# A change to a kernel

A Trainium2 kernel in Tile. Each change is traced through the code before it is run; then its result is given, and at the end why.

## The inputs

From the reference program:

~~~python
D_MODEL = 1024
BATCH = 1
SEQ = 256
DEPTH = 2
CHUNK = 64
EPS = 1e-6
ROPE_BASE = 10000.0
RET_HEADS = 4
RET_DIM = 128
RET_VDIM = 128
ATT_HEADS = 8
ATT_DIM = 64
ATT_LEFT_CHUNKS = 8
REL_CLIP = 128
REL_SIZE = CHUNK - 1 + REL_CLIP + 1
SB_HEADS = 16
SB_DIM = 64
SB_BLOCK = 128
N_EXPERTS = 16
N_GROUPS = 4
TOP_K = 2
D_EXPERT = 512
N_EVEN = (DEPTH + 1) // 2
N_ODD = DEPTH // 2
RET_W = RET_HEADS * RET_DIM
RET_VW = RET_HEADS * RET_VDIM
ATT_W = ATT_HEADS * ATT_DIM
EVEN_IN = 2 * RET_W + 2 * RET_VW + 3 * ATT_W
EVEN_MIX = RET_VW + ATT_W
EVEN_SPLITS = (RET_W, 2 * RET_W, 2 * RET_W + RET_VW, 2 * RET_W + 2 * RET_VW,
               2 * RET_W + 2 * RET_VW + ATT_W, 2 * RET_W + 2 * RET_VW + 2 * ATT_W)
SB_W = SB_HEADS * SB_DIM
ODD_IN = 3 * SB_W
HEAD_DIM = 64
ROPE_DIM = HEAD_DIM // 4
ROPE_THETA = 500000.0
Q_BLOCK = 128
FOX_HEADS = D_MODEL // (2 * HEAD_DIM)
NSA_HEADS = D_MODEL // (2 * HEAD_DIM)
NSA_KV_GROUPS = 2
NSA_HPG = NSA_HEADS // NSA_KV_GROUPS
def setup_inputs(seed=0):
    out = dict(first_inputs(seed))
    for name, value in second_inputs(seed + 1).items():
        if name != "x":
            out[name + "_2"] = value
    return out
def setup_inputs(seed=0):
    import zlib
    import numpy as np
    out = dict(_drawn_inputs(seed))
    spreads = {}
    factors = {'att_q_norm_g': 8.0,
     'att_k_norm_g': 3.837,
     'ev_cmp_pos_k_2': 29.431,
     'ev_cmp_pos_v_2': 4.089,
     'od_lambda_2': 8.0,
     'od_subln_g_2': 64.0,
     'att_rel_bias': 3.241}
    for name, (base, spread) in spreads.items():
        noise = np.random.default_rng([zlib.crc32(name.encode()), seed]).standard_normal(out[name].shape)
        drawn = base * np.exp(spread * noise) if base else spread * noise
        out[name] = __import__('jax').numpy.asarray(drawn.astype(out[name].dtype))
    for name, factor in factors.items():
        out[name] = (out[name] * factor).astype(out[name].dtype)
    return out
~~~

## The kernel

This version passes the check below. Parts that the changes do not touch are left out, as marked.

~~~python
import math
from collections import deque
from contextlib import ExitStack, contextmanager
import numpy as np
import concourse.bass as bass
import concourse.tile as tile
from concourse import mybir
from concourse._compat import with_exitstack
F32 = mybir.dt.float32
F32R = mybir.dt.float32r
BF16 = mybir.dt.bfloat16
I32 = mybir.dt.int32
# ... lines 13 to 17 left out
P = 128
D = 1024
S = 256
KD = 8
# ... lines 22 to 29 left out
FIRST = 2
# ... lines 31 to 56 left out
def shape_constants():
# ... lines 58 to 63 left out
    keep, ko = _pack([
# ... lines 65 to 67 left out
        ("before", np.tile(np.concatenate([np.arange(4)[None, :] > np.arange(4)[:, None],
                                           np.arange(4)[None, :] < np.arange(4)[:, None]], axis=1).reshape(1, 32), (P, 1))),
# ... lines 70 to 72 left out
        ("slots", np.tile(np.arange(1, 257), (P, 1))),
# ... lines 74 to 87 left out
    t = np.arange(S)
# ... lines 89 to 106 left out
    return {"keep": keep, "masks": masks, "sums": sums, "first": first, "hot": np.ascontiguousarray(hot)}, ko, fo
class Net:
    def __init__(self, ctx, tc, I, C, ko, fo):
        self.tc, self.nc, self.I, self.C = tc, tc.nc, I, C
# ... lines 111 to 114 left out
        self.ring = en(tc.tile_pool(name="ring", bufs=RING))
        self.hl = en(tc.tile_pool(name="hl", bufs=HL))
        self.sp = en(tc.tile_pool(name="sp", bufs=2))
        self.htp = en(tc.tile_pool(name="ht", bufs=1))
# ... lines 119 to 124 left out
        self.stream, self.split_units, self.raws, self.live, self.hold = deque(), deque(), {}, 0, False
    @contextmanager
    def shared(self, name):
        with self.tc.tile_pool(name=name, bufs=SHARED, reuse_waits="tile") as self.xr:
# ... lines 129 to 132 left out
    def phase(self, name, ring=0, shared=False):
        tc = self.tc
        with ExitStack() as es:
            private = es.enter_context(tc.tile_pool(name=name, bufs=1, reuse_waits="tile"))
            if ring:
                extra = es.enter_context(tc.tile_pool(name=name + "_ring", bufs=ring, reuse_waits="tile"))
                self.turn = [self.ring] * RING + [extra] * ring
                if shared:
                    self.turn = [self.xr] * 2 + self.turn[:RING] + [self.xr] * (SHARED - 2) + [self.hl] * HL + \
                        [extra] * ring + [self.htp]
# ... lines 143 to 150 left out
    def bank(self, shape, name="bk", dt=F32):
# ... lines 152 to 156 left out
        elif len(shape) == 4:
# ... lines 158 to 179 left out
    def slot(self, shape):
        pool = self.turn[self.nload % len(self.turn)]
        self.nload += 1
        return pool.tile(shape, F32, tag="hTlo" if pool is self.htp else "w", name="w")
# ... lines 184 to 197 left out
    def plan_rows(self, W, ks=None):
# ... lines 199 to 208 left out
    def plan_out(self, W, order=None):
# ... lines 210 to 235 left out
        I = self.I
# ... lines 237 to 419 left out
    def hT_tiles(self):
        return (self.htp.tile([P, KD, S], F32R, tag="hThi", name="hThi"),
                self.htp.tile([P, KD, S], F32R, tag="hTlo", name="hTlo"))
# ... lines 423 to 431 left out
    def norm_cols(self, ps, hT, t, k0, A=None, B=None, both=False):
# ... lines 433 to 440 left out
        if B is None:
            f = self.sp.tile([P, 4, P], F32, tag="e1", name="hTf")
# ... lines 443 to 454 left out
        f = self.sp.tile([P, 4, P], F32, tag="e1", name="hTf")
# ... lines 456 to 503 left out
    def spread(self, ap, rs, scale=1.0):
        ps = self.bank([P, S], name="rsb")
# ... lines 506 to 508 left out
        R = ap.tile([P, S], F32, name="rsb")
# ... lines 510 to 533 left out
    def start(self):
        nc, I = self.nc, self.I
        self.kt = self.gp.tile([P, self.C["keep"].shape[1]], F32, name="kt")
# ... lines 537 to 552 left out
        cc = self.sp.tile([8, P], F32, tag="gt", name="cc")
        o, r, n = self.ko["inv2"]
        self.dma(cc, I["c"].rearrange("o (k p) -> (o k) p", p=P))
        self.dma(self.kt[:, 0:o + n], self.C["keep"][:, 0:o + n])
# ... lines 557 to 559 left out
    def biases(self):
        I = self.I
        v = self.sp.tile([P, P], F32, tag="e2", name="v1")
# ... lines 563 to 570 left out
    def vectors(self, ap):
        nc, I = self.nc, self.I
# ... lines 573 to 576 left out
        self.dma(self.kt[:, o:], self.C["keep"][:, o:])
# ... lines 578 to 598 left out
        mk = self.sp.tile([P, 4 * P], F32, tag="e2", name="mk")
# ... lines 600 to 621 left out
    def ada(self, n, aside=False):
        nc, I = self.nc, self.I
        for l, w, half in [self.ada_todo.popleft() for _ in range(n)]:
# ... lines 625 to 628 left out
            if aside:
                row = self.sp.tile([P, 512], F32, tag="gt", name="adarow")
            else:
                ps = self.bank([P, 512], name="ada")
            for r in range(2):
                raw = self.ada_raw.popleft() if self.ada_raw else self.ada_part(l, w, half, r)
                for j in range(4):
# ... lines 636 to 639 left out
                    elif r + j == 0:
# ... lines 641 to 644 left out
            if not aside:
                row = self.sp.tile([P, 512], F32, tag="gt", name="adarow")
# ... lines 647 to 676 left out
    def out_start(self, oT, W, ks, parts, order=None):
# ... lines 678 to 720 left out
    def add_gated(self, gate):
        nc = self.nc
        def done(t, ps):
            for c in range(2):
                tmp = self.sp.tile([P, 512], F32, tag="gt" if t else "e2", name="gt2")
# ... lines 726 to 730 left out
    def post_norm(self, ps, t, gbc, rs=None, out=None):
# ... lines 732 to 738 left out
        for c in range(2):
            tmp.append(self.sp.tile([P, 512], F32, tag="e2", name="gt2"))
# ... lines 741 to 782 left out
    def p_T(self, ap, p, bufs=2):
# ... lines 784 to 812 left out
    def rel_setup(self, ap):
        nc, I = self.nc, self.I
# ... lines 815 to 822 left out
        rbT = self.sp.tile([96, 2, 8], F32, tag="gt", name="rbT")
# ... lines 824 to 827 left out
        ext = self.sp.tile([8, 384], F32, tag="gt", name="rbE")
# ... lines 829 to 831 left out
    def mixer0(self):
        nc, I = self.nc, self.I
        W = I["even_w_in"][0]
        fo = self.fo
        with self.phase("m0") as ap:
            oT = ap.tile([P, KD, S], F32R, name="oTh"), ap.tile([P, KD, S], F32R, name="oTl")
# ... lines 838 to 874 left out
            def rotated(dst):
                def evac(t, ps):
                    v = ps.rearrange("p (h two d) -> p h two d", h=4, two=2)
                    t1 = self.sp.tile([P, 4, 2, 64], F32, tag="e1", name="e1")
                    t2 = self.sp.tile([P, 4, 2, 64], F32, tag="e2", name="e2")
# ... lines 880 to 893 left out
            def normed(i, g, scale):
                def evac(t, ps):
                    sq = self.sp.tile([P, 512], F32, tag="e1", name="e1")
# ... lines 897 to 902 left out
                    qn = self.sp.tile([P, 8, 64], F32, tag="e2", name="e2")
                    nc.vector.tensor_tensor(qn, ps.rearrange("p (h d) -> p h d", h=8),
                                            r.unsqueeze(2).to_broadcast([P, 8, 64]), op=ALU.mult)
                    if not att:
                        att["qk"] = self.sp.tile([P, 2, 4, S], F32, tag="xn", name="aqk", bufs=1)
# ... lines 908 to 969 left out
            for t in range(2):
                sq = self.sp.tile([P, 512], F32, tag="e1", name="e1")
# ... lines 972 to 975 left out
                g = self.sp.tile([P, 4, 128], F32, tag="e2", name="e2")
# ... lines 977 to 1003 left out
            def out(h):
# ... lines 1005 to 1007 left out
                o = self.bank([P, S], name="ao")
# ... lines 1009 to 1017 left out
    def router(self, l):
# ... lines 1019 to 1021 left out
        rwa = self.sp.tile([P, KD, NE], F32, tag="gt", name="rwa")
        self.rwp = self.sp.tile([P, KD, 2, NE], F32R, tag="e1", name="rwp")
# ... lines 1024 to 1027 left out
        rwb = self.sp.tile([P, KD, NE], F32, tag="gt", name="rwb")
# ... lines 1029 to 1033 left out
    def moe(self, l):
        nc, I, tc = self.nc, self.I, self.tc
# ... lines 1036 to 1038 left out
        with self.phase(f"moe{l}", MOE_RING, True) as mp:
# ... lines 1040 to 1046 left out
            kept = self.sp.tile([P, 4, 256], F32R, tag="gate", name="kept")
# ... lines 1048 to 1054 left out
            def logits(t):
# ... lines 1056 to 1060 left out
                lg[t] = self.sp.tile([2 * NE, P], F32, tag="gt", name="lg")
# ... lines 1062 to 1079 left out
            for t in range(2):
                scored(t)
            self.warm(WARM[2])
            nc.scalar.activation(sc, sc, AF.Sigmoid)
            parts(1)
            sel = mp.tile([P, 2, 16], F32, name="sel")
            V.tensor_tensor(sel, sc, rbias.unsqueeze(1).to_broadcast([P, 2, 16]), op=ALU.add)
            def rank(val, n, nm):
                c = self.sp.tile([P, n, 4, 8], F32, tag="gt", name=nm + "c")
                own = val.unsqueeze(3).to_broadcast([P, n, 4, 4])
                other = val.unsqueeze(2).to_broadcast([P, n, 4, 4])
                V.tensor_tensor(c[:, :, :, 0:4], other, own, op=ALU.is_gt)
                V.tensor_tensor(c[:, :, :, 4:8], other, own, op=ALU.is_ge)
                m = self.k("before").rearrange("p (a b) -> p a b", a=4).unsqueeze(1).to_broadcast([P, n, 4, 8])
                V.tensor_tensor(c, c, m, op=ALU.mult)
                r = mp.tile([P, n, 4], F32, name=nm + "r")
                V.tensor_reduce(r, c, axis=AX.X, op=ALU.add)
                return r
            sel4 = sel.rearrange("p t (g e) -> p (t g) e", e=4)
            pair = mp.tile([P, 8, 6], F32, name="pair")
            V.tensor_tensor(pair[:, :, 0:3], sel4[:, :, 0:3], sel4[:, :, 1:4], op=ALU.add)
            V.tensor_tensor(pair[:, :, 3:5], sel4[:, :, 0:2], sel4[:, :, 2:4], op=ALU.add)
            V.tensor_tensor(pair[:, :, 5:6], sel4[:, :, 0:1], sel4[:, :, 3:4], op=ALU.add)
            gs = mp.tile([P, 2, 4], F32, name="gs")
            V.tensor_reduce(gs.rearrange("p t g -> p (t g)"), pair, axis=AX.X, op=ALU.max)
            re = rank(sel4, 8, "e")
            rg = rank(gs, 2, "g")
            V.tensor_scalar(re, re, 1.5, None, op0=ALU.is_lt)
            pick = mp.tile([P, 2, 16], BF16, name="pick")
            V.scalar_tensor_tensor(pick.rearrange("p t (g e) -> p (t g) e", e=4),
                                   rg.rearrange("p t g -> p (t g)").unsqueeze(2).to_broadcast([P, 8, 4]), 0.5, re,
                                   op0=ALU.is_lt, op1=ALU.mult)
            pr = self.bank([P, 2, 16], name="pr")
            ones = self.b16["ones"]
            mm(pr[:, 0, :], self.b16["lexc"], pick[:, 0, :], start=True, stop=True)
            mm(pr[:, 1, :], ones, pick[:, 0, :], start=True, stop=False)
            mm(pr[:, 1, :], self.b16["lexc"], pick[:, 1, :], start=False, stop=True)
            rk = mp.tile([P, 2, 16], F32, name="rk")
            V.scalar_tensor_tensor(rk, pr, 1.0, pick, op0=ALU.add, op1=ALU.mult)
            pc = self.bank([1, 16], name="pc")
            mm(pc, ones[:, 0:1], pick[:, 0, :], start=True, stop=False)
            mm(pc, ones[:, 0:1], pick[:, 1, :], start=False, stop=True)
            self.warm(WARM[3])
            cnt = mp.tile([1, 8], F32, name="cnt")
            V.tensor_reduce(cnt, pc.rearrange("p (a b) -> p a b", b=2), axis=AX.X, op=ALU.max)
            for p in range(FIRST):
                V.tensor_tensor(cnt[:, 7:8], cnt[:, p:p + 1], cnt[:, 7:8], op=ALU.max)
            cnti = mp.tile([1, 8], I32, name="cnti")
            V.tensor_copy(cnti, cnt)
            cs = mp.tile([P, 2, 16], F32, name="cs")
            V.tensor_tensor(cs, sc, pick, op=ALU.mult)
            den = mp.tile([P, 2], F32, name="den")
            V.tensor_reduce(den, cs, axis=AX.X, op=ALU.add)
            V.reciprocal(den, den)
            V.tensor_tensor(cs, cs, den.unsqueeze(2).to_broadcast([P, 2, 16]), op=ALU.mult)
            ch = mp.tile([P, 2, 16], F32R, name="ch")
            cl = mp.tile([P, 2, 16], F32R, name="cl")
            self.split(cs, ch, cl)
            def hot(ps, c0, n):
                m, ohs = 2 * len(ps), []
                io = slots[:, c0:c0 + n].unsqueeze(1).to_broadcast([P, m, n])
                for t in range(2):
                    if m == 4:
                        oh = kept[:, t, :].rearrange("p (e s) -> p e s", e=m)
                    else:
                        oh = mp.tile([P, m, n], F32R, tag=f"oh{m}{t}", name="oh")
                    e = rk[:, t, 2 * ps[0]:2 * ps[0] + m].unsqueeze(2).to_broadcast([P, m, n])
                    V.tensor_tensor(oh, e, io, op=ALU.is_equal)
                    ohs.append(oh.rearrange("p e s -> p (e s)"))
                return ohs
            def gather(oh, hg, k0=0, k1=KD):
                n = hg.shape[2]
                per = min(512 // n, 4)
                for b0 in range(k0, k1, per):
                    ph = self.bank([P, per, n], name="ph")
                    for b in range(per):
                        for i, (t, xx) in enumerate(((0, xh), (0, xl), (1, xh), (1, xl))):
                            pin(mm(ph[:, b, :], xx[:, t, 128 * (b0 + b):128 * (b0 + b) + 128], oh[t],
                                   start=i == 0, stop=i == 3))
                    for b in range(per):
# ... lines 1160 to 1177 stand in the diff
                for i in range(P // m):
                    e = 2 * p + i % 2
                    nc.scalar.copy(ws[m * i:m * i + m, :], pw[m * i:m * i + m, e:e + 1])
                return Sm, ws
            def up(p, W):
                new = p % 2 == 0
                if new:
                    hg = self.sp.tile([P, KD, 256], F32, tag="xn", name="hg", bufs=1)
                    self.first = hot((p, p + 1), 0, 64), hg
                    gather(*self.first, 0, 4)
                oh, hg = self.first
                q = slice(128 * (p % 2), 128 * (p % 2) + 128)
                pg = self.bank([P, 512], name="pg")
                pu = self.bank([P, 512], name="pu")
                for w, pp in ((W[0], pg), (W[1], pu)):
                    for k in range(KD):
                        if new and w is W[0] and k == 4:
                            gather(oh, hg, 4, 8)
                        for j in range(2):
                            pin(mm(pp[64 * j:64 * j + 64, :], hg[:, k, q][:, 64 * j:64 * j + 64], w[j][k // 4][:, k % 4, :],
                                   start=k == 0, stop=k == KD - 1, tile_position=(0, 64 * j)))
                if self.pending:
                    self.pending()
                Sm, ws = places([oh[t][:, q] for t in range(2)], p, 0)
                hd = self.sp.tile([P, 512], F32, tag="e1", name="hd")
                nc.scalar.activation(hd, pg, AF.Silu)
                V.tensor_tensor(hd, hd, pu, op=ALU.mult)
                pt = self.bank([P, 4, P], name="hT")
                for k in range(4):
                    self.tr(pt[:, k, :], hd[:, 128 * k:128 * k + 128])
                hidT = self.sp.tile([P, 4, P], F32, tag="e2", name="hidT")
                V.tensor_copy(hidT, pt)
                return hidT, Sm, ws
            def scatter(py, t, c, Sm, eh, el):
                mm(py, Sm, eh, start=True, stop=False)
                mm(py, Sm, el, start=False, stop=True)
                xs = self.x[:, t, 512 * c:512 * c + 512]
                V.tensor_tensor(xs, xs, py, op=ALU.add)
            def down(W, hidT, Sm, ws, last=False):
                eo = self.htp.tile([P, 4, 512], F32R, tag="hThi", name="eo")
                po = [self.bank([P, 512], name="po") for c in range(2)]
                for k0 in (0, 2):
                    for c in range(2):
                        for k in range(k0, k0 + 2):
                            for j in range(2):
                                pin(mm(po[c][64 * j:64 * j + 64, :], hidT[:, k, 64 * j:64 * j + 64],
                                       W[2][j][k // 2][:, k % 2, 512 * c:512 * c + 512], start=k == 0, stop=k == 3,
                                       tile_position=(0, 64 * j)))
                eh, el = [eo[:, c, :] for c in range(2)], [eo[:, 2 + c, :] for c in range(2)]
                order = [(c, t) for c in range(2) for t in range(2)]
                def back(n=4):
                    for c, t in [order.pop(0) for i in range(n)]:
                        scatter(self.bank([P, 512], name="py"), t, c, Sm[:, 128 * t:128 * t + 128], eh[c], el[c])
                for c in range(2):
                    cs = slice(512 * c, 512 * c + 512)
                    of = self.sp.tile([P, 512], F32, tag="gt", name="of")
                    V.scalar_tensor_tensor(of, po[c], ws, gate[:, cs], op0=ALU.mult, op1=ALU.mult)
                    if last and c:
                        back(1)
                    nc.scalar.copy(eh[c], of)
                    lo = V.tensor_tensor(el[c], of, eh[c].bitcast(F32), op=ALU.subtract)
                    if last:
                        pin(lo)
                    if last and c == 0:
                        self.table("natural_log_exp_and_others")
                self.pending = back
                if last:
# ... lines 1245 to 1251 stand in the diff
                pp = self.bank([P, 512], name="pgu")
                for gu in ((0, 1),) if W else ((0,), (1,)):
                    w = W[:2] if W else [weights(src, 512, p, self.spare) if c in gu else None
                                         for c, src in enumerate(("exp_w_gate", "exp_w_up"))]
                    for k in range(KD):
                        for c in gu:
                            for j in range(2):
                                i = 2 * c + j
                                mm(pp[32 * i:32 * i + 32, :], hg[:, k, 32 * j:32 * j + 32], w[c][j][k // 4][:, k % 4, :],
                                   start=k == 0, stop=k == KD - 1, tile_position=(0, 32 * i))
# ... lines 1262 to 1268 stand in the diff
                for k in range(4):
                    self.tr(pt[:, k, :], hd[:, 128 * k:128 * k + 128])
# ... lines 1271 to 1277 stand in the diff
                    for i in range(4):
                        j, c = i % 2, i // 2
                        mm(po[32 * i:32 * i + 32, :], hidT[:, k, 32 * j:32 * j + 32],
                           w[j][k // 2][:, k % 2, 512 * c:512 * c + 512], start=k == 0, stop=k == 3,
                           tile_position=(0, 32 * i))
                of = self.sp.tile([P, 512], F32, tag="gt", name="of")
                for c in range(2):
# ... lines 1285 to 1295 stand in the diff
                    for t in range(2):
                        scatter(self.bank([P, 512], name="py"), t, c, Sm[h, 128 * t:128 * t + 128], eh[h, :], el[h, :])
            def rounds(p, r, W):
                if r < 7:
                    with tc.If(count > 32 + 32 * r):
                        if p == 7 and r == 1:
# ... lines 1302 to 1308 stand in the diff
            def weights(src, step, p, into=None):
                w = I[src][l, 2 * p], I[src][l, 2 * p + 1]
                n = w[0].shape[1]
                into = [t.rearrange("p (k n) -> p k n", n=n) for t in into or [self.slot([P, 2048]) for i in range(4)]]
                cut = [(j, k0) for k0 in range(0, w[0].shape[0], step) for j in range(2)]
                t = [self.fetch(raw, w[j][k0:k0 + step, :]) for raw, (j, k0) in zip(into, cut)]
# ... lines 1315 to 1335 stand in the diff
                    down(W, *own, True)
    def mixer1(self):
        nc, I = self.nc, self.I
        W = I["odd_w_in"][0]
        V, Sc = nc.vector, nc.scalar
        mm = nc.tensor.matmul
        with self.phase("m1", 1) as ap:
            oT = ap.tile([P, KD, S], F32R, name="oTh"), ap.tile([P, KD, S], F32R, name="oTl")
            hT = self.norm_T(self.x, *self.scale_shift(1, 0))
            part = {}
            nuinc = ap.tile([P, P], F32R, name="nuinc")
            nones = ap.tile([P, P], F32R, name="nones")
            def dense(g):
                qkv = self.room()[:, 0:1536].rearrange("p (i b s) -> p i b s", i=3, b=2)
                part[g] = qT, kT, v = [qkv[:, i] for i in range(3)]
                yield from self.lin_rows(hT, W[:, 2048 + 256 * g:2304 + 256 * g], lambda t, ps: self.copy(v[:, t, :], ps))
                yield from self.lin_cols(hT, W[:, 256 * g:256 * g + 256],
                                         lambda b, ps: Sc.activation(qT[:, b, :], ps, AF.Copy, scale=0.125))
                yield from self.lin_cols(hT, W[:, 1024 + 256 * g:1280 + 256 * g], lambda b, ps: self.copy(kT[:, b, :], ps))
            st = {}
            us = self.sp.tile([P, 5, 384], F32, tag="xn", name="us", bufs=1)
            def scores(i):
                if i % 4 == 0:
                    self.drain()
                    if i < 12:
                        self.todo.append(dense(i // 4 + 1))
                    else:
                        self.todo.append(self.out_start(oT, I["odd_w_out"][0], 6, [(0, 0), (0, 1), (1, 0)]))
                b, m = 64 * (i % 2), i % 4 // 2
                qT, kT, _ = part[i // 4]
                q, k = qT[b:b + 64, m, :], kT[b:b + 64, m, :]
                z = self.bank([P, 384], name="z")
                mm(z[:, 0:256], k[:, 0:128], q, start=True, stop=False)
                mm(z[:, 256:384], k[:, 128:256], q[:, 128:256], start=False, stop=False)
                self.add_mask(z, "stick")
                u = us[:, i % 5, :]
                V.tensor_scalar(u, z, 60.0, None, op0=ALU.min)
                Sc.activation(u, u, AF.Exp)
                Sc.activation(u, u, AF.Ln, bias=1.0)
                V.tensor_tensor(u, u, z, op=ALU.max)
                uh = ap.tile([P, 384], F32R, tag="uh", name="uh", bufs=2)
                ul = ap.tile([P, 384], F32R, tag="ul", name="ul", bufs=2)
                self.split(u, uh, ul)
                st[i] = z, uh, ul
            def sums(i):
                z, *uu = st[i]
                for u in uu:
                    mm(z[:, 0:256], nuinc, u[:, 0:256], start=False, stop=False, skip_group_check=True)
                    mm(z[:, 128:256], nones, u[:, 256:384], start=False, stop=False, skip_group_check=True)
                    mm(z[:, 256:384], nuinc, u[:, 256:384], start=False, stop=u is uu[1], skip_group_check=True)
                a = ap.tile([P, 384], F32, tag="a", name="a", bufs=2)
                Sc.activation(a, z, AF.Exp)
                st[i] = a
            def out(i):
                b, a = 64 * (i % 2), st[i]
                if i % 2 == 0:
                    st["o"] = self.bank([P, 256], name="so")
                o, v = st["o"], part[i // 4][2]
                vs = slice(64 * (i % 4), 64 * (i % 4) + 64)
                mm(o[b:b + 64, :], v[:, 0, vs], a[:, 0:256], start=True, stop=False, tile_position=(0, b))
                mm(o[b:b + 64, 128:256], v[:, 1, vs], a[:, 256:384], start=False, stop=True, tile_position=(0, b))
                if i % 2:
                    Sc.copy(oT[0][:, i // 2, :], o)
                    V.tensor_tensor(oT[1][:, i // 2, :], o, oT[0][:, i // 2, :].bitcast(F32), op=ALU.subtract)
                    self.ready = i // 2 + 1
            pin = self.tc.keep_in_program_order
            first = self.sp.tile([P, 2, P], F32, tag="e2", name="sums")
            pin(nc.gpsimd.dma_start(first, self.C["sums"][:, P:].rearrange("p (i q) -> p i q", i=2)))
            self.run(dense(0))
            self.flush()
            self.along(self.ada(8, True), ADA1)
            pin(V.tensor_copy(nones, first[:, 0, :]))
            pin(V.tensor_copy(nuinc, first[:, 1, :]))
            self.pipe(16, (scores, sums, out), 1.1)
            self.drain()
            self.settle()
            self.router(1)
            self.out_end(self.add_gated(self.gate[1, 2]), False)
    def rope_setup(self):
        nc = self.nc
        V = nc.vector
        with self.tc.tile_pool(name="rp", bufs=1) as rp:
# ... lines 1418 to 1447 left out
    def rope_rows(self, view, t, nh):
# ... lines 1449 to 1451 left out
        a = self.sp.tile([P, 4, nh, 8], F32, tag="e2", name="rope")
# ... lines 1453 to 1458 left out
    def mixer2(self):
        nc, I = self.nc, self.I
        V, Sc, G = nc.vector, nc.scalar, nc.gpsimd
        mm = nc.tensor.matmul
        W = I["ev_w_in_2"][0]
        with self.phase("m2") as ap:
# ... lines 1465 to 1473 left out
            nqT = ap.tile([P, 4, S], F32, name="nqT")
            kT2 = ap.tile([P, 2, S], F32, name="kT2")
# ... lines 1476 to 1479 left out
            fall = ap.tile([72, S], F32R, name="fall")
# ... lines 1481 to 1491 left out
            def dense(g):
                c0 = 256 * g
                if not fx:
                    fx["qk"] = self.sp.tile([P, 2, 4, S], F32, tag="xn", name="fqk", bufs=1)
# ... lines 1496 to 1510 left out
            def prepared(t):
# ... lines 1512 to 1515 left out
                qs = self.sp.tile([P, 4, 2, 64], F32, tag="gt", name="qs")
# ... lines 1517 to 1531 left out
            def forget():
# ... lines 1533 to 1542 left out
                pg = self.bank([72, S], name="fall")
# ... lines 1544 to 1549 left out
            def compressed():
# ... lines 1551 to 1557 left out
                pp = self.bank([P, 2, 16], name="posT")
                for i in range(2):
                    self.tr(pp[:, i, :], pos[:, i, :])
                V.tensor_copy(posT, pp)
                for i, (nm, c0) in enumerate((("k", 520), ("v", 648))):
# ... lines 1563 to 1568 left out
                    Y[nm] = self.sp.tile([P, 16, 2, 16], F32, tag="e1", name="Y")
# ... lines 1570 to 1581 left out
                for nm in "kv":
# ... lines 1583 to 1588 left out
                    part.append(self.sp.tile([P, P], F32, tag="e2", name="cpart"))
# ... lines 1590 to 1611 left out
                rep = self.sp.tile([P, 2, 4, 16], F32, tag="e2", name="rep")
# ... lines 1613 to 1639 left out
                pt = self.bank([P, S], name="csT")
# ... lines 1641 to 1655 left out
            def nout(i):
# ... lines 1657 to 1659 left out
                if br == 0:
                    cz["o"] = self.bank([P, S], name="no")
# ... lines 1662 to 1682 left out
            def out(h):
                if h % 2 == 0:
                    return
                o = self.bank([P, S], name="fo")
# ... lines 1687 to 1696 left out
            oT = ap.tile([P, KD, S], F32R, name="oTh"), ap.tile([P, KD, S], F32R, name="oTl")
# ... lines 1698 to 1705 left out
    def mixer3(self):
        nc, I = self.nc, self.I
        V, Sc, G = nc.vector, nc.scalar, nc.gpsimd
        mm = nc.tensor.matmul
        W = I["od_w_in_2"][0]
        lam_init = 0.8 - 0.6 * math.exp(-0.3 * 1)
        with self.phase("m3") as ap:
# ... lines 1713 to 1729 left out
            def dense(g):
                qT = ap.tile([P, 2, S], F32, tag="qT", name="qT", bufs=2)
                kT = ap.tile([P, 2, S], F32, tag="kT", name="kT", bufs=2)
                v = ap.tile([P, 2, 256], F32, tag="v", name="v", bufs=2)
                part[g] = qT, kT, v
                def rotated(dst, sc):
                    def evac(t, ps):
                        rows = self.sp.tile([P, 256], F32, tag="e1", name="e1")
# ... lines 1738 to 1774 left out
            def out(h):
# ... lines 1776 to 1785 left out
                def turn():
                    ps = self.bank([P, S], name="trr")
# ... lines 1788 to 1796 left out
            oT = ap.tile([P, KD, S], F32R, name="oTh"), ap.tile([P, KD, S], F32R, name="oTl")
# ... lines 1798 to 1819 left out
    def cross(self, l):
        nc, I = self.nc, self.I
        V, Sc = nc.vector, nc.scalar
        mm = nc.tensor.matmul
        with self.phase(f"ca{l}") as ap:
            kT, v = self.kv[:, 0], self.kv[:, 1]
            qT = ap.tile([P, 2, S], F32, name="qT")
            keys = self.memory_keys(l)
            hT, fs = self.norm_raw(ap, self.sand(l, 2),
                               (ap.tile([P, KD, S], F32R, name="hTh"), ap.tile([P, KD, S], F32R, name="hTl")),
                                   lambda t, hT: (next(keys), next(keys)))
            self.run(keys)
            oT = ap.tile([P, 2, S], F32R, name="oTh"), ap.tile([P, 2, S], F32R, name="oTl")
# ... lines 1833 to 1871 left out
            for t in range(2):
                oo = self.sp.tile([P, 512], F32, tag="e1", name="e1")
# ... lines 1874 to 1881 left out
    def ffn(self, l, out=None):
        nc, I = self.nc, self.I
        V, Sc = nc.vector, nc.scalar
        mm = nc.tensor.matmul
        with self.phase(f"ff{l}", 2) as ap:
# ... lines 1887 to 1907 left out
            fh = ap.tile([P, 2, S], F32R, name="fh")
            fl = ap.tile([P, 2, S], F32R, name="fl")
# ... lines 1910 to 1921 left out
            def up(f):
                pp = self.bank([P, 2, 256], name="pgu")
                for i, W in enumerate((wg, wu)):
                    wh, wl = self.unit(W)
                    for k in range(KD):
                        self.mm3(pp[:, i, :], (wh[:, k, :], wl[:, k, :]), (hi[:, k, :], lo[:, k, :]), k == 0, k == KD - 1)
                    self.free()
                g = ap.tile([P, 256], F32, tag="g", name="g", bufs=3)
                if not rsb:
                    rsb.append(self.spread(ap, rs))
                V.tensor_tensor(g, pp[:, 0, :], rsb[0], op=ALU.mult)
                Sc.activation(g, g, AF.Silu)
                V.tensor_tensor(g, g, pp[:, 1, :], op=ALU.mult)
                gh = ap.tile([P, 256], F32R, tag="gh", name="gh", bufs=6)
                gl = ap.tile([P, 256], F32R, tag="gl", name="gl", bufs=6)
                self.split(g, gh, gl)
                act[f] = gh, gl
            def down(f, t, cc=(0, 1)):
                if t == 0:
                    act[f] += self.unit(wd)
                gh, gl, wh, wl = act[f]
                ts = slice(128 * t, 128 * t + 128)
                for c in cc:
                    cs = slice(512 * c, 512 * c + 512)
                    self.mm3(y[t][c], (gh[:, ts], gl[:, ts]), (wh[:, 0, cs], wl[:, 0, cs]), f == 0, f == nf - 1,
                             f >= late)
                if t and 1 in cc:
                    self.free()
            late = nf - 4
            for f in range(2, nf + 1):
                if f == 2:
                    turned(0)
                if f < nf:
                    up(f)
                if f == 2:
                    turned(1)
                if f == nf:
                    down(late, 1)
                for d in ((0, 1) if f == 2 else (f - 1,)):
                    down(d, 0)
                    if d < late:
                        down(d, 1)
            self.post_norm(y[0], 0, gbc, (rs, rsd), out)
            self.hold = True
            for c in range(2):
                for f in range(late + 1, nf):
                    down(f, 1, (c,))
            self.post_norm(y[1], 1, gbc, (rs, rsd), out)
@with_exitstack
def tile_net(ctx, tc, I, C, ko, fo, out, stages=None):
    nc = tc.nc
    net = Net(ctx, tc, I, C, ko, fo)
    on = lambda s: stages is None or s in stages
# ... lines 1975 to 1992 left out
    with net.shared("x1"):
        if on("mix1"):
            net.mixer1()
        elif on("moe1"):
# ... lines 1997 to 2025 left out
    arrays, I = {}, {}
# ... lines 2027 to 2029 left out
        I[name] = nc.dram_tensor(f"in_{name}", a.shape, mybir.dt.from_np(a.dtype), kind="ExternalInput").ap()
# ... lines 2031 to 2040 left out
~~~

## The check

Each version is built for the chip and then run in the instruction-level simulator with its race detector on. The run must end, and the outputs must be finite and agree with the reference within bounds. A version can fail by a data race, a semaphore race, a deadlock, NaN or inf, wrong values, a read of memory that it has not written, or a refusal by the build. The simulator fills memory that was never written with NaN and refuses most reads of bytes that still belong to an earlier tile. Tile gives a tile its slot at its first write; tiles of one tag take their slots in the order in which the code first writes them, while other ready work may be reordered; a deadlock over slots is found when the kernel is built. The race detector takes semaphore waits and drains, with what follows from them, as order. Queue order serves between TensorE's matmuls and transposes, except in the row-tile case below; on another engine it does not order a compute instruction's write after an earlier compute instruction's read, whatever the distance. It also counts as data races, when nothing orders them, two engines on one PSUM bank and 32-partition quadrant, reads included; two matmuls from different row tiles of one tiling mode into one bank and quadrant; and two Pool instructions in which different Q7 cores both read or both write the same 16 partitions, the cores being counted from each operand's start partition. A wait on an engine's compute instruction covers its earlier compute instructions. Most reads of SBUF or PSUM bytes last written under another tensor's name are refused, padding included.

## Change 1, to the kernel above

~~~diff
--- before.py
+++ after.py
@@ -1160,18 +1160,18 @@
                         k = b0 + b
                         nc.scalar.activation(hg[:, k, :], ph[:, b, :], AF.Identity,
                                              scale=A[:, k:k + 1], bias=B[:, k:k + 1])
-            def places(oh, p, r, keep=True):
+            def places(oh, p, r):
                 pS = self.bank([P, 256], name="pS")
                 pw = self.bank([P, 16], name="pw")
                 for t in range(2):
                     self.tr(pS[:, 128 * t:128 * t + 128], oh[t].bitcast(F32))
                     mm(pw, oh[t], ch[:, t, :], start=t == 0, stop=False)
                     mm(pw, oh[t], cl[:, t, :], start=False, stop=t == 1)
-                if keep:
-                    Sm = kept[:, 3 if r else 2, :]
+                if not r:
+                    Sm = kept[:, 2, :]
                     ws = mp.tile([P, 1], F32, tag="ws", name="ws", bufs=3)
                 else:
-                    Sm = self.sp.tile([P, 256], F32R, tag="e1", name="Sma")
+                    Sm = self.sp.tile([P, 256], F32R, tag="e2", name="Sma")
                     ws = mp.tile([P, 1], F32, tag="wsa", name="wsa")
                 nc.scalar.copy(Sm, pS)
                 m = 32 if r else 64
@@ -1245,7 +1245,7 @@
                     back(3)
                     if l:
                         self.split_ahead(PRE)
-            def more_up(p, r, W, hidT, keep):
+            def more_up(p, r, W, hidT):
                 oh = hot((p,), 32 + 32 * r, 32)
                 hg = self.sp.tile([P, KD, 64], F32, tag="e1", name="hga")
                 gather(oh, hg)
@@ -1262,7 +1262,7 @@
                 twice = self.sp.tile([P, 2, 2, 64], F32R, tag="gt", name="ohd")
                 for t in range(2):
                     V.tensor_copy(twice[:, t], oh[t].unsqueeze(1).to_broadcast([P, 2, 64]))
-                Sm, ws = places([twice[:, t].rearrange("p c s -> p (c s)") for t in range(2)], p, r, keep)
+                Sm, ws = places([twice[:, t].rearrange("p c s -> p (c s)") for t in range(2)], p, r)
                 hd = self.sp.tile([P, 512], F32, tag="gt", name="hda")
                 nc.scalar.copy(hd, pp)
                 pt = self.bank([P, 4, P], name="hT")
@@ -1271,7 +1271,7 @@
                 nc.scalar.activation(hidT, pt[:, :, 0:64], AF.Silu)
                 V.tensor_tensor(hidT, hidT, pt[:, :, 64:128], op=ALU.mult)
                 return Sm, ws
-            def more_down(p, W, hidT, Sm, ws, own=False):
+            def more_down(p, W, hidT, Sm, ws):
                 po = self.bank([P, 512], name="po")
                 w = W[2] if W else weights("exp_w_down", 256, p, self.spare)
                 for k in range(4):
@@ -1285,11 +1285,7 @@
                     h = slice(64 * c, 64 * c + 64)
                     V.scalar_tensor_tensor(of[h, :], po[h, :], ws[h, :], gate[h, 512 * c:512 * c + 512], op0=ALU.mult,
                                            op1=ALU.mult)
-                if own:
-                    eh, el = (self.sp.tile([P, 512], F32R, tag="e1", name="eoa") for i in range(2))
-                else:
-                    eo = self.htp.tile([P, 4, 512], F32R, tag="hThi", name="eo")
-                    eh, el = eo[:, 0, :], eo[:, 1, :]
+                eh, el = (self.sp.tile([P, 512], F32R, tag="e1", name="eoa") for i in range(2))
                 self.split(of, eh, el)
                 for c in range(2):
                     h = slice(64 * c, 64 * c + 64)
@@ -1302,7 +1298,7 @@
                             self.spare = [self.slot([P, 2048]) for i in range(4)]
                         for pp, w in [(p, W)] + [(e, None) for e in range(FIRST if p == 7 else 0)]:
                             hidT = self.sp.tile([P, 4, 64], F32, tag="gt", name="hidTa")
-                            Sm, ws = more_up(pp, r, w, hidT, False)
+                            Sm, ws = more_up(pp, r, w, hidT)
                             more_down(pp, w, hidT, Sm, ws)
                         rounds(p, r + 1, W)
             engines = (mybir.EngineType.PE, mybir.EngineType.DVE, mybir.EngineType.Activation)
@@ -1315,21 +1311,20 @@
                 return t[0::2], t[1::2]
             for p in range(8):
                 W = [weights("exp_w_gate", 512, p), weights("exp_w_up", 512, p), weights("exp_w_down", 256, p)]
-                if p >= FIRST:
-                    count = nc.values_load(cnti[0:1, p:p + 1], min_val=0, max_val=S,
-                                           engines=engines + (mybir.EngineType.SP,) * (p == 7))
-                own = up(p, W)
                 if p < FIRST:
-                    down(W, *own)
-                elif p < 7:
-                    hidT = self.sp.tile([P, 4, 64], F32, tag="e2", name="hidTb")
+                    down(W, *up(p, W))
+                    continue
+                count = nc.values_load(cnti[0:1, p:p + 1], min_val=0, max_val=S,
+                                       engines=engines + (mybir.EngineType.SP,) * (p == 7))
+                if p < 7:
                     with tc.If(count > 64):
-                        Sm, ws = more_up(p, 1, W, hidT, True)
+                        hidT = self.sp.tile([P, 4, 64], F32, tag="gt", name="hidTa")
+                        Sm, ws = more_up(p, 1, W, hidT)
+                        more_down(p, W, hidT, Sm, ws)
                         rounds(p, 2, W)
-                    down(W, *own)
-                    with tc.If(count > 64):
-                        more_down(p, W, hidT, Sm, ws, True)
+                    down(W, *up(p, W))
                 else:
+                    own = up(p, W)
                     rounds(p, 1, W)
                     self.turn, self.nload = [self.ring] * RING, 0
                     self.resume()
~~~

### Trace

1. The diff, hunk by hunk.
- `places`: `keep` is dropped. With r == 0, Sm is `kept[:, 2, :]` and ws has tag "ws" (bufs 3). With r > 0, Sm is an sp tile of tag "e2" (was "e1", or `kept[:, 3]`) and ws has tag "wsa".
- `more_up` loses `keep`, and its call to `places` follows.
- `more_down` loses `own`. eh and el are always two sp tiles of tag "e1"; the htp "hThi" branch is gone.
- `rounds`: the call loses an argument.
- Main loop: p < 2 runs `down(W, *up(p, W))`. For p = 2..6 one `tc.If(count > 64)` holds more_up, more_down and rounds(p, 2), placed before `up` and `down`. hidT there is tag "gt" instead of "e2". For p = 7 the order is unchanged.

2. Names and arguments. `up` calls `places([...], p, 0)`, `more_up(p, 1, W, hidT)` passes four values, and `rounds` passes `pp, r, w, hidT`. `more_down(p, W, hidT, Sm, ws)` takes five. `count` is loaded before both uses. `own` is set in the p = 7 branch before the final `down(W, *own, True)`. Every call matches its signature.

3. Does `if not r` select what `keep` selected? `up` passes 0 and gets `kept[:, 2]`, as before. more_up is only called with r >= 1: 1 in the p < 7 block, 2 and above through rounds(p, 2), and 1 and above at p = 7. `m = 32 if r else 64` fits: r = 1 gives 4 blocks of 32 rows with e = 2p + i % 2, covering all 128 rows of ws. `kept[:, 3]` has no reader left.

4. The delayed scatter is the main hazard. `down(p-1)` ends with `self.pending = back`, and `back` reads `Sm` = `kept[:, 2]` and `eo` in htp "hThi". It runs inside `up(p)`. The If now lies between them. At p = 2, the pending closure from p = 1 holds eo and kept[:, 2] through the whole If. Does the If write either? more_up writes Sma (e2), and more_down writes eoa (e1). Had more_down still taken "hThi", it would have needed the slot that the uncalled closure is yet to read. The line `eh, el = (self.sp.tile([P, 512], F32R, tag="e1", name="eoa") for i in range(2))` removes that. hot with one pair has m = 2 and writes tiles `oh20` and `oh21`, so kept[:, 0:2] is untouched.

5. Then `up(p)` itself. `self.pending()` precedes `places(..., p, 0)`, so kept[:, 2] is read by the old scatters before it is rewritten, and Tile draws the write-after-read. For even p, `hot((p, p + 1), 0, 64)` writes kept[:, 0] and kept[:, 1] before that, rows the closure does not read. For odd p = 3, `self.first` still refers to kept[:, 0:2] and hg (tag "xn", bufs 1) from p = 2. The If at p = 3 allocates nothing of tag "xn" and writes no kept row, so both survive.

6. Slots of "gt" (2), in first-write order inside one more_up/more_down: twice, hda, hidTa, of. hidTa is created first but first written by `nc.scalar.activation(hidT, pt[:, :, 0:64], AF.Silu)`, after hda. twice takes slot 0 and hda slot 1. hidTa needs twice released, and its readers in `places` came earlier. of needs hda released, whose last readers are the transposes before hidTa's write. hidTa stays in its slot while of is written in the other. No cycle forms, and rounds(p, 2) repeats the pattern after more_down has finished with both. Moving hidT from e2 to gt therefore does not hold a slot that a predecessor needs.

7. Slots of "e1" (2): hga, eh, el. hga's last readers are the up matmuls. eh takes the other slot, and el takes hga's. With Sma left in e1 this would have been hga, Sma, eh, el, with Sma, eh and el all live in the scatters: three tiles for two slots. The move of Sma to "e2" closes that. The `hd` of the preceding `up` ends at its transposes in the same `up`, so neither slot is held on entry.

8. Slots of "e2" (2). At p < 7 only Sma is live in the If; hidT of `up(p-1)` ended in `down(p-1)`. At p = 7, `own` holds hidT in e2 across all rounds, leaving one slot. Round r = 1 takes Sma for pp = 7, releases it after four scatter pairs, then Sma for e = 0, then e = 1, then the nested r = 2. Each is released before the next first write, because no Sma outlives its more_down. Nothing else in rounds uses e2. One slot suffices.

9. p = 7 with the other persistent data. own's Sm is kept[:, 2], and rounds has r >= 1, so it is never overwritten. own's ws is tag "ws" while rounds uses "wsa". eo for the last down is first written after the rounds. `up(7)` has already run the pending closure of 6. The spare weight tiles come from `self.slot` exactly as before. What `self.resume` and `split_ahead` take is left out, but they stand after the rounds as before.

10. Are the operands fully written and legal? gather with n = 64 has per = 4, b0 = 0 and 4, so hga's 8 columns are all written. `of` is written on rows 0:64 and 64:128 before split. Sma is written whole by `nc.scalar.copy(Sm, pS)`, 256 columns. Sma and eoa are both F32R for scatter, with the same partition base h = 0 or 64. The Pool engine appears nowhere in the printed changed lines; `split`'s body is left out, but it was already called inside the same If.

11. PSUM. more_down's scatters contract over rows 0:64 and 64:128, which are different row tiles. Each `scatter` call takes its own `self.bank`, and its two matmuls share the same rows h. Two row tiles meet in a bank only after the `V.tensor_tensor(xs, xs, py)` read has released it. The If now follows `down(p-1)`, whose po tiles are read out by `of`. `back` takes its banks only when called, so no bank is held across the If. The chooser in `bank` is partly left out.

12. Values. more_up gathers from xh and xl, not from self.x, so changing the order of the additions to self.x changes only fp32 rounding. Slots 64 to 95 come from r = 1, then 96 onward from rounds(p, 2), whose guard is count > 96. Experts with p < 2 are covered at p = 7 through the maximum in cnt[7]. `back` pops its four (c, t) pairs once, in `up(p)` outside any If, so no scatter is skipped when the branch is not taken.

13. Registers and weights. `values_load` names PE, DVE and Activation for p < 7. With W given, more_up and more_down call no `weights`, so no SP work enters the If. W[p] is fetched before the If and read by both it and up/down; the last of its tiles are released after `down(p)`. The ring does not need a later expert's tile before that point. Space does not grow: hidTb is gone, and the new e2 tile is 1 KiB in a 2 KiB slot.

14. Weighing. The riskiest access is the pending scatter's read of eo and kept[:, 2] after an intervening If. It is closed by eoa in "e1" together with Sma in "e2", and the slot counts of e1, e2 and gt come out free of cycles. The remaining doubt is in the left-out bodies of `bank`, `split` and the If handling. The forecast is that this version should pass.

Verdict before the run: it passes the check (chance of passing: 88 in 100).

### Result

The version deadlocked.

~~~text
DeadlockException: Deadlock detected!
Tile w_10364 (needed by I-10365, InstDMACopy from kernel.py::185) is waiting for a slot of tag 'w' (without tag= or offset=, a tile's tag is its name) of pool 'ring' (bufs=5); all of that tag's slots are held by w_7440, w_7445, w_7446, w_7447, w_7448.
Tile Sma_7643 (needed by I-7546, BassTileConditionalBlock from kernel.py::1296) is waiting for a slot of tag 'e2' of pool 'sp' (bufs=2); only 1 of that tag's slots is held (by hidT_7544), but this control-flow block can't start until as many are free as its body uses.
If the tiles on a line above must be live at the same time, raise bufs= for their tag or give some of them another tag.
  line 2032, in kernel: with tile.TileContext(nc, schedule_with_timeline_sim=True) as tc:
~~~

## Trying a fix

The second line of the message carries the fault: `Sma_7643` needs tag "e2" for the conditional of line 1296, `tc.If` in `rounds`, while `hidT_7544` holds one of the two slots. That hidT belongs to `own = up(p, W)` at p = 7; only `down(W, *own, True)`, after the rounds, reads it. The body writes several Sma tiles, so the block asks for both slots before starting. Step 8 counted one Sma at a time, but a block reserves its body's use up front. Moving Sma to "e2" set this off. The first line's `w_10364`, wanting a ring slot, is likely a later load stuck behind the expert-7 weights. At p = 7 Sma can go to storage outside "e2"; "e1" here serves hga, eh and el. The unread row `kept[:, 3, :]` fits without a slot.

~~~diff
--- before.py
+++ after.py
@@ -1172,5 +1172,5 @@
                     ws = mp.tile([P, 1], F32, tag="ws", name="ws", bufs=3)
                 else:
-                    Sm = self.sp.tile([P, 256], F32R, tag="e2", name="Sma")
+                    Sm = kept[:, 3, :]
                     ws = mp.tile([P, 1], F32, tag="wsa", name="wsa")
                 nc.scalar.copy(Sm, pS)
~~~

The body of `rounds` now takes no "e2" slot, so hidT may stay there. It still asks for both slots of "e1" and "gt", which are free once `up(7)` ends. Row 3 of `kept` has the same dtype and width, overlaps neither the pending Sm nor the gathered one-hots, and each rewrite waits for the earlier scatters. No space is added. Remaining doubt: another reservation hidden behind this one. Chance of passing: 88 in 100.

The patched version passed the check.

The run confirms that moving `Sma` off "e2" cures the fault; the patched version was not run on a chip. It keeps the merged If and the dropped arguments, but gives up the second `Sma` slot: each copy into `kept[:, 3, :]` waits for the earlier scatters. "the expert-7 weights" is false: p = 7 loads experts 14 and 15, by `w = I[src][l, 2 * p], I[src][l, 2 * p + 1]`. Tying the first line to them is a guess at left-out lines.

## Why change 1 failed

The deciding rule is in the message: "this control-flow block can't start until as many are free as its body uses". At p = 7 the block waits for `hidT`'s slot, and the `down` that would release it stands behind the block. The kernel before the change was protected by placement: `Sma` in "e1", `eo` in "hThi", and nothing of "e2" in the rounds.

On a chip. The build stops while the instructions are being ordered, so no program exists and nothing reaches a chip.

The trace in hindsight. Step 8 went wrong. It saw the held tile ("`own` holds hidT in e2 across all rounds, leaving one slot") and closed with "One slot suffices". It assumed that slots inside an If are granted tile by tile, as in straight code, so that each `Sma` could reuse the single free slot.

The printed code gave the three facts: `hidT` with tag="e2" in `up`, `own = up(p, W)` before `rounds(p, 1, W)`, and repeated `Sma` allocations in a tag with bufs=2.

Step 7 rightly found that "e1" cannot carry `Sma`, eh and el. The move to "e2" does close that conflict; whether "e2" had room at p = 7 was left to step 8. Step 3 had already named the way out: "`kept[:, 3]` has no reader left", the row that the patched version uses. Step 14 repeated the error by calling the e2 count free of cycles; the message names neither "e1" nor "gt", and the patched version passed with those two used as before the patch, but for nothing new in them.

To carry over. When a change alters which tags a `tc.If` body uses, or which tiles are held across the block, count for each such tag the slots the whole body uses, nested blocks included, and compare them with the slots left over by tiles that the body itself does not use and that are written before the block and read after it. Tiles that follow one another in the body can still use several slots: here the block needed both, though in code order only one `Sma` was live at a time.
